# A change to a kernel

A Trainium2 kernel in raw Bass. Each change is traced through the code before it is run; then its result is given, and at the end why.

## The inputs

From the reference program:

~~~python
D_MODEL = 1024
BATCH = 1
SEQ = 256
DEPTH = 1
N_META = 16
S5_GROUP = 16
S5_GROUPS = 32
S5_WIDTH = S5_GROUP * S5_GROUPS
S5_STATE = 64
DT_MIN = 0.001
DT_MAX = 0.1
HG_HEADS = 4
HG_HEAD_DIM = 128
HG_WIDTH = HG_HEADS * HG_HEAD_DIM
CHUNK = 64
N_BRANCH = 2
IN_WIDTH = S5_WIDTH + 4 * HG_WIDTH + N_BRANCH * D_MODEL
IN_SPLITS = (S5_WIDTH, S5_WIDTH + HG_WIDTH, S5_WIDTH + 2 * HG_WIDTH,
             S5_WIDTH + 3 * HG_WIDTH, S5_WIDTH + 4 * HG_WIDTH)
N_EXPERTS = 32
TOP_K = 4
D_EXPERT = D_MODEL
SWIGLU_ALPHA = 1.702
SWIGLU_LIMIT = 7.0
MOE_BLOCK = 256
EPS = 1e-6
kernel_name = "hybrid_s5_hgrn2_moe_meta"
~~~

The reference program's inputs, by name, type and shape:

~~~text
x: float32 [1, 256, 1024]
meta_tokens: float32 [16, 1024]
norm1_gain: float32 [1, 1024]
w_in: float32 [1, 1024, 4608]
s5_lambda_re: float32 [1, 32, 64]
s5_lambda_im: float32 [1, 32, 64]
s5_log_dt: float32 [1, 32]
s5_b_re: float32 [1, 32, 64, 16]
s5_b_im: float32 [1, 32, 64, 16]
s5_c_re: float32 [1, 32, 16, 64]
s5_c_im: float32 [1, 32, 16, 64]
s5_d: float32 [1, 32, 16]
s5_w_glu: float32 [1, 512, 512]
hgrn_lb_logits: float32 [2, 512]
hgrn_norm_gain: float32 [1, 512]
w_branch_s5: float32 [1, 512, 1024]
w_branch_hgrn: float32 [1, 512, 1024]
w_out: float32 [1, 1024, 1024]
norm2_gain: float32 [1, 1024]
w_router: float32 [1, 1024, 32]
b_router: float32 [1, 32]
w_gate_up: float32 [1, 32, 1024, 2048]
b_gate_up: float32 [1, 32, 2048]
w_down: float32 [1, 32, 1024, 1024]
b_down: float32 [1, 32, 1024]
final_norm_gain: float32 [1024]
~~~

## The kernel

This version passes the check below. Parts that the changes do not touch are left out, as marked.

~~~python
from contextlib import ExitStack
import numpy as np
import concourse.bass as bass
from concourse import mybir
F32 = mybir.dt.float32
I32 = mybir.dt.int32
U32 = mybir.dt.uint32
ALU = mybir.AluOpType
ACT = mybir.ActivationFunctionType
AX = mybir.AxisListType.X
P = 128
META, SEQ = 16, 256
TOK = META + SEQ
D = 1024
KD = D // P
W5 = 512
KW = W5 // P
HEADS = 4
STATES = 32 * 64
ST = STATES // P
TT = SEQ // P
E = 32
TOPK = 4
SLOTS = 64
EXTRA = 20
ITEMS = E + EXTRA
UP, DOWN = 4, 2
PIECES = UP + DOWN
PC = 4096
PLACES = 10
HEAD, ROUND = 2, 5
HOME = [4, 5, 2, 3, 8, 9, 6, 7, 0, 1]
RING = 8
EPS = 1e-6
LIMIT = 7.0
LEVELS = [64, 32, 16, 8, 4, 2, 1]
MAGIC = 1.5 * 2.0 ** 23
TWO_PI = 6.2831850
GELU_C = 2 * 0.7978845608028654
C_ID, C_TRI, C_MASK = 0, P, 2 * P
C_T = C_MASK + len(LEVELS) * 64
C_IE = C_T + TOK
C_IS = C_IE + E
C_GC = C_IS + SLOTS
C_GB = C_GC + 4
C_PI = C_GB + 2
C_SEL = C_PI + 1
C_ALL = C_SEL + META
# ... lines 49 to 68 left out
def build(nc, a, out):
    with ExitStack() as ctx:
        def sb(name, shape, dt=F32):
            return ctx.enter_context(nc.sbuf_tensor(name, shape, dt))
        def sem(name):
            return ctx.enter_context(nc.semaphore(name))
# ... lines 75 to 89 left out
        idx = sb("idx", [1, ITEMS + 4], I32)
        def at(t, lo, *dims):
            n = int(np.prod(dims))
            v = t[:, lo:lo + n]
            if len(dims) == 1:
                return v
            names = "abcd"[:len(dims)]
            return v.rearrange("p (%s) -> p %s" % (" ".join(names), " ".join(names)),
                               **{k: d for k, d in zip(names, dims)})
        gatesf, w_mix = mixed[:, 0:2 * KD * SEQ], mixed[:, 2 * KD * SEQ:14336]
        gates = gatesf.rearrange("p (a b) -> p a b", a=2 * KD)
        BEYOND = 6144
        def home(place, n=1):
            if HOME[place] < RING:
                return ringf[:, HOME[place] * PC:(HOME[place] + n) * PC]
            lo = BEYOND + (HOME[place] - RING) * PC
            return mixed[:, lo:lo + n * PC]
# ... lines 107 to 128 left out
        NT = TOK
        work = [at(ringf, B0 + i * NT, NT) for i in range(17)]
        turns, rnd, frac = work[0:2], work[2:4], work[4:6]
# ... lines 132 to 176 left out
        gt = at(mixed, 2048, 512)
        sgm = at(mixed, 2560, 512)
# ... lines 179 to 186 left out
        ysl = at(mixed, 5632, 512)
# ... lines 188 to 193 left out
        ps = [ctx.enter_context(nc.psum_tensor(f"ps{i}", [P, 512], F32)) for i in range(8)]
# ... lines 195 to 199 left out
        cnt, cx, first = (rout[0:E, 348 + j:349 + j] for j in range(3))
# ... lines 201 to 206 left out
        half = rout[0:1, 636:638]
# ... lines 208 to 213 left out
        for n in """consts xload0 xload1 meta rows ident_in gain1_in gain1_turned gain1_ready s5rows bload cload glu_w branch5_w branchh_w out_w expert_rows
# ... lines 215 to 226 left out
                    pick_ready gathered xg_ready gate_in gate_sg h_done
                    ct_mm ct_ready ysl_ready comb0 comb1 added1 piece_used w_last xgs_ready xg_turned
                    grow_in down_bias last_sum
                    acol dch ach w_gate w_up ohb_ready h_turned hT_ready w_pickw var_in root_out""".split():
            s[n] = sem(n)
        landed = [sem(f"landed{i}") for i in range(PLACES)]
        x_d = a["x"].rearrange("b (t p) d -> p (b t) d", p=P)
        win_d = a["w_in"].rearrange("l (k p) n -> p (l k) n", p=P)
        gu_d = a["w_gate_up"].rearrange("l e (i p u j) n -> p (l e i) u (j n)", i=UP // 2, p=P, u=2)
        gu2_d = a["w_gate_up"].rearrange("l e (i p j) n -> p (l e i) (j n)", i=UP // 2, p=P)
        dn_d = a["w_down"].rearrange("l e (i p q) n -> p (l e i) (q n)", i=DOWN, p=P)
        GROUPS = [0, 2, 1, 3, 4, 5, 6, 7, 8]
        NG = len(GROUPS)
        V_GROUP = 3
        SUM_PARTS = (NG, 0)
        PROJ = [(n, m) for n in range(NG) for m in range(3 if GROUPS[n] == V_GROUP else 4)]
        PROJ.insert(PROJ.index((V_GROUP + 1, 1)), SUM_PARTS)
        LOOP_TILES = [(2, 1), (2, 1), (2, 1), (1, 2), (2, 1), (2, 1), (2, 1), (2, 0)]
        def load_piece(q, e, r):
            i, place = r % PIECES, r % PLACES
            if i < UP:
                q.dma_start(home(place).rearrange("p (a n) -> p a n", a=1), gu_d[:, bass.ds(e * (UP // 2) + i // 2, 1), i % 2, :])\
                    .then_inc(landed[place], 16)
            else:
                q.dma_start(home(place).rearrange("p (a n) -> p a n", a=1), dn_d[:, bass.ds(e * DOWN + (i - UP), 1), :])\
                    .then_inc(landed[place], 16)
        def load_pair(q, e, r):
            i, place = r % PIECES, r % PLACES
            q.dma_start(home(place, 2).rearrange("p (a n) -> p a n", a=1), gu2_d[:, bass.ds(e * (UP // 2) + i // 2, 1), :])\
                .then_inc(landed[place], 16)
        def in_pair(r):
            return False
        def landings(r):
            alone = [n for n in range(r % PLACES, r + 1, PLACES) if not (in_pair(n) and n % 2)]
            per_round = [n for n in range(PLACES, PLACES + ROUND * PIECES)
                         if n % PLACES == r % PLACES and not (in_pair(n) and n % 2)]
            return len(alone), len(per_round)
        block = ctx.enter_context(nc.Block())
        @block.sync
        def _(sp):
            for t in range(TT):
                sp.dma_start(x[:, t, :], x_d[:, t, :]).then_inc(s["xload%d" % t], 16)
            for n in range(NG):
                if n >= 2:
                    sp.wait_ge(s["proj"], 1 + max(q for q, tile in enumerate(PROJ) if tile[0] == n - 2))
                g = GROUPS[n]
                sp.dma_start(win[n % 2], win_d[:, :, g * 512:(g + 1) * 512]).then_inc(s["win%d" % (n % 2)], 16)
                if n == 0:
                    sp.dma_start(bre, a["s5_b_re"].rearrange("l (i g) p h -> (g p) (l i) h", g=2)).then_inc(s["bload"], 16)
                    sp.dma_start(bim, a["s5_b_im"].rearrange("l (i g) p h -> (g p) (l i) h", g=2)).then_inc(s["bload"], 16)
                    sp.dma_start(cn[:, 0], a["s5_c_re"].rearrange("l (t g) h p -> (g h) (l t) p", t=4)).then_inc(s["cload"], 16)
                    sp.dma_start(cn[:, 1], a["s5_c_im"].rearrange("l (t g) h p -> (g h) (l t) p", t=4)).then_inc(s["cload"], 16)
# ... lines 279 to 282 left out
                if n == 5:
                    sp.dma_start(w_bh, a["w_branch_hgrn"].rearrange("l (k p) n -> p (l k) n", p=P)).then_inc(s["branchh_w"], 16)
            sp.wait_ge(s["proj"], len(PROJ))
            sp.dma_start(w_out, a["w_out"].rearrange("l (k p) n -> p (l k) n", p=P)).then_inc(s["out_w"], 16)
            sp.wait_ge(s["o_mm"], 1)
# ... lines 288 to 301 left out
                             a["b_gate_up"].rearrange("l e n -> (l e) n")[:, D * h + 512 * b:D * h + 512 * b + 512])\
                    .then_inc(s["expert_rows"], 16)
            load_piece(sp, 0, 5)
            sp.wait_ge(s["ysl_ready"], 1)
            for h in range(2):
                sp.dma_start(ysl[SLOTS * h:SLOTS * h + E, :],
                             a["b_down"].rearrange("l e n -> (l e) n")[:, 512 * h:512 * h + 512]).then_inc(s["down_bias"], 16)
            sp.wait_ge(s["wo_mm"], 5)
            for r in (6, 8, 9):
                load_piece(sp, 1, r)
            for r in range(PLACES, PLACES + ROUND * PIECES):
                sp.wait_ge(s["piece_used"], r - PLACES + 1)
                load_piece(sp, r // PIECES, r)
            sp.wait_ge(s["idx_ready"], 1)
            rounds = sp.value_load(idx[0:1, ITEMS + 2:ITEMS + 3], min_val=(E - HEAD) // ROUND, max_val=(ITEMS - HEAD) // ROUND)
            def load_more(q, lo, hi):
                e = None
                for r in range(lo, hi):
                    if e is None or r % PIECES == 0:
                        e = sp.value_load(idx[0:1, bass.ds(q * ROUND + r // PIECES, 1)], min_val=0, max_val=E - 1)
                    if not in_pair(r):
                        sp.wait_ge(s["piece_used"], q * (ROUND * PIECES) + (r - PLACES + 1))
                        load_piece(sp, e, r)
                    elif r % 2 == 0:
                        sp.wait_ge(s["piece_used"], q * (ROUND * PIECES) + (r - PLACES + 2))
                        load_pair(sp, e, r)
            with sp.Fori(1, rounds) as q:
                load_more(q, PLACES, PLACES + ROUND * PIECES)
            load_more(rounds, PLACES, HEAD * PIECES)
            sp.wait_ge(s["piece_used"], rounds * (ROUND * PIECES) + (HEAD * PIECES - PLACES + 1))
            sp.dma_start(fgain, a["final_norm_gain"].rearrange("(o n) -> o n", o=1).to_broadcast([P, D])).then_inc(s["lastgain"], 16)
            for t in range(TT):
                sp.wait_ge(s["w_last"], t + 1)
                sp.dma_start(out.rearrange("b (t p) d -> p (b t) d", p=P)[:, t, :], x2[:, t, :]).then_inc(s["out_stored"], 16)
            sp.wait_ge(s["out_stored"], 16 * TT)
        @block.gpsimd
        def _(pool):
            nc.gpsimd.memset(ones[:, :], 1.0).then_inc(s["ones_set"], 1)
            pr = lambda n, k: a[n].rearrange("l (k p) -> (l k) p", p=P)
            pool.dma_start(xm[:, :], a["meta_tokens"]).then_inc(s["meta"], 16)
            pool.dma_start(prow[0:8, :], pr("norm2_gain", 8)).then_inc(s["rows"], 16)
            pool.dma_start(prow[8:16, :], pr("hgrn_lb_logits", 8)).then_inc(s["rows"], 16)
            pool.dma_start(prow[16:20, :], pr("hgrn_norm_gain", 4)).then_inc(s["rows"], 16)
            pool.dma_start(grow[:, :], a["norm2_gain"].rearrange("l (i c) -> (l i) c", c=4 * P)).then_inc(s["grow_in"], 16)
            pool.dma_start(prow[20:24, :], a["s5_d"].rearrange("l (k g) h -> (l k) (g h)", k=4)).then_inc(s["rows"], 16)
        @block.scalar
        def _(act):
            n_ach = [0]
            def link(ins):
                n_ach[0] += 1
                ins.then_inc(s["ach"], 1)
                act.wait_ge(s["ach"], n_ach[0])
            def f(o, i, fn, **k):
                return nc.scalar.activation(o, i, fn, **k)
            act.dma_start(small[0:ST, 0:2], a["s5_log_dt"].rearrange("l (i g) -> (l i) g", g=2)).then_inc(s["s5rows"], 16)
            act.dma_start(cst[:, 0:P], a["shape_consts"][:, 0:P]).then_inc(s["ident_in"], 16)
# ... lines 358 to 361 left out
            def root(n, v):
                act.wait_ge(s["var_in"], n)
                f(v, v, ACT.Sqrt).then_inc(s["root_out"], 1)
# ... lines 365 to 369 left out
            link(f(xmn, xm[:, :], ACT.Square, accum_out=small[0:META, 8:9]))
            f(small[0:META, 8:9], small[0:META, 8:9], ACT.Sqrt, scale=1.0 / D, bias=zero_c[0:META, 2:3]).then_inc(s["root_out"], 1)
            act.wait_ge(s["inv_m"], 1)
            f(xmn, xm[:, :], ACT.Identity, scale=small[0:META, 9:10]).then_inc(s["xm_ready"], 1)
            act.wait_ge(s["gain1_ready"], 1)
            act.wait_ge(s["turned_x"], TT)
# ... lines 376 to 378 left out
            act.wait_ge(s["s5r_ang"], 1)
            f(s5r[:, 6, :], s5r[:, 5, :], ACT.Sin, scale=TWO_PI).then_inc(s["s5r_sin"], 1)
            f(s5r[:, 7, :], s5r[:, 5, :], ACT.Sin, scale=TWO_PI / 2).then_inc(s["s5r_sin"], 1)
            act.wait_ge(s["s5r_v"], 1)
            f(s5r[:, 4, :], s5r[:, 2, :], ACT.Exp).then_inc(s["s5r_exp"], 1)
            def turns_of(i):
                if i >= 2:
                    act.wait_ge(s["rounded"], i - 1)
                link(f(turns[i % 2], steps, ACT.Identity, scale=s5c[:, 1, i:i + 1]))
                f(rnd[i % 2], turns[i % 2], ACT.Identity, bias=zero_c[:, 3:4]).then_inc(s["ph"], 1)
            def sines_of(i):
                act.wait_ge(s["rounded"], i + 1)
                if i >= 2:
                    act.wait_ge(s["xs5"], i - 1)
                if i >= 1:
                    act.wait_ge(s["sines"], i)
                link(f(absf, frac[i % 2], ACT.Abs))
                f(sinT[i % 2], frac[i % 2], ACT.Sin, scale=-TWO_PI)
                f(cosT[i % 2], absf, ACT.Sin, scale=-TWO_PI, bias=zero_c[:, 1:2]).then_inc(s["sines"], 1)
            n_proj = [0]
            def proj_copy(dst, rows=P):
                n = n_proj[0]
                n_proj[0] += 1
                act.wait_ge(s["proj"], n + 1)
                f(dst, ps[n % 2][0:rows, 0:dst.free_size()], ACT.Copy).then_inc(s["proj_free"], 1)
            dsts = [uT[:, m, :] for m in range(4)]
            dsts += [kT[:, m, :] for m in range(4)] + [qT[:, m, :] for m in range(4)]
# ... lines 406 to 408 left out
            def next_proj(n=1):
                for _ in range(n):
                    d = dsts.pop(0)
                    proj_copy(*d) if isinstance(d, tuple) else proj_copy(d)
# ... lines 413 to 426 left out
            for i in range(ST):
# ... lines 428 to 443 left out
                if i == ST - 2:
# ... lines 445 to 450 left out
                    link(last)
            f(sg, qT, ACT.Sigmoid).then_inc(s["q_sig"], 1)
            f(osg, ogT[:, :, :], ACT.Sigmoid).then_inc(s["og_sig"], 1)
            f(bT, kT, ACT.Ln).then_inc(s["logf"], 1)
            next_proj(LOOP_TILES[-1][0] - 1)
            f(kc.rearrange("p (a n) -> p a n", a=KW), kT[:, :, META:TOK], ACT.Identity, scale=-1.0, bias=ones[:, 0:1])
            act.wait_ge(s["logf"], 1)
            f(kT[:, :, 0:META], kT[:, :, 0:META], ACT.Identity, scale=-1.0, bias=ones[:, 0:1]).then_inc(s["kc_ready"], 1)
            def decay_exp(n):
                act.wait_ge(s["decay_in"], n + 1)
                f(dec[n % 2], dec[n % 2], ACT.Exp).then_inc(s["decay_out"], 1)
# ... lines 462 to 466 left out
            act.wait_ge(s["gelu_in"], 1)
            f(yt, yt, ACT.Sigmoid, scale=GELU_C).then_inc(s["gelu_sig"], 1)
            decay_exp(1)
            act.wait_ge(s["og_gated"], 1)
# ... lines 471 to 482 left out
            while dsts:
                next_proj()
            act.wait_ge(s["proj_free"], len(PROJ))
            for b in range(4):
                f(gates[:, 4 * b:4 * b + 4, :], gates[:, 4 * b:4 * b + 4, :], ACT.Sigmoid).then_inc(s["gate_sig"], 1)
            act.wait_ge(s["o_mm"], 1)
            for b in range(2):
                f(o2[:, 512 * b:512 * b + 512], ps[4 + b][:, :], ACT.Square).then_inc(s["o2_ready"], 1)
            act.wait_ge(s["ms_mm"], 1)
            f(rms[:, 0:8], ps[7][:, 0:8], ACT.Sqrt, scale=1.0 / P, bias=zero_c[:, 2:3]).then_inc(s["rms_out"], 1)
            def lay_sum(n, t, lo, hi, bank):
                act.wait_ge(s["sum_turned"], n)
                f(sumT[:, lo:hi, t * P:(t + 1) * P], ps[bank][:, 0:(hi - lo) * P].rearrange("p (a n) -> p a n", a=hi - lo), ACT.Copy)\
                    .then_inc(s["sumT_ready"], 1)
            def normed(t):
                act.wait_ge(s["inv_ready"], t + 1)
                f(x2[:, t, :], x[:, t, :], ACT.Identity, scale=small[:, 34 + t:35 + t]).then_inc(s["x2_ready"], 1)
            lay_sum(1, 0, 0, 4, 4)
            root(3, small[:, 32:33])
# ... lines 502 to 507 left out
            normed(1)
            act.wait_ge(s["logits_in"], TT)
            for t in range(TT):
                f(ex[t], lg[t], ACT.Exp, bias=nmx[t]).then_inc(s["exped"], 1)
            nc.scalar.preload_act_table(ACT.Sigmoid)
            def lay_gathered(w, bank):
                act.wait_ge(s["gathered"], w + 1)
                f(xgS, ps[bank][:, :], ACT.Copy).then_inc(s["xgs_ready"], 1)
            lay_gathered(0, 6)
            act.wait_ge(s["count_ready"], 1)
            n_items = act.value_load(idx[0:1, ITEMS:ITEMS + 1], min_val=E, max_val=ITEMS)
            def combine_parts(w):
                act.wait_ge(s["ct_mm"], w + 1)
                f(ctr, ps[3][:, 0:SEQ], ACT.Copy).then_inc(s["ct_ready"], 1)
            combine_parts(0)
            with act.Fori(0, n_items) as w:
                act.wait_ge(s["gate_in"], w + 1)
                f(sgm, gt, ACT.Sigmoid, scale=1.702).then_inc(s["gate_sg"], 1)
                lay_gathered(w + 1, 2)
                combine_parts(w + 1)
                act.wait_ge(s["piece_used"], (w + 1) * PIECES)
                f(ysl, ps[2][:, :], ACT.Copy).then_inc(s["ysl_ready"], 1)
            nc.scalar.preload_act_table(ACT.Sqrt)
            act.wait_ge(s["added1"], n_items + 1)
            for t in range(TT):
                act.wait_ge(s["last_sum"], t + 1)
                link(f(squares, x[:, t, :], ACT.Square, accum_out=small[:, 40 + t:41 + t]))
                f(small[:, 40 + t:41 + t], small[:, 40 + t:41 + t], ACT.Sqrt, scale=1.0 / D, bias=zero_c[:, 2:3])\
                    .then_inc(s["root_out"], 1)
        @block.tensor
        def _(pe):
            def mm(o, l, r, start, stop):
                return nc.tensor.matmul(o, l, r, start=start, stop=stop, skip_group_check=True)
            def tr(o, i, n=P):
                return nc.tensor.transpose(o, i, ident[0:n, 0:n])
            def keep_warm(n, bank=2):
                for _ in range(n):
                    mm(ps[bank][:, 0:P], ones[:, :], ones[:, :], True, True)
            pe.wait_ge(s["ones_set"], 1)
            keep_warm(14, 7)
# ... lines 548 to 561 left out
            def proj_tile(n, m):
                q = n_proj[0]
                n_proj[0] += 1
                if (n, m) == SUM_PARTS:
                    pe.wait_ge(s["proj_free"], PROJ.index((V_GROUP, 2)) + 1)
                    mm(ps[q % 2][0:META, :], cst[:, C_SEL:C_SEL + META], v_parts, True, True).then_inc(s["proj"], 1)
                    return
                g = GROUPS[n]
# ... lines 570 to 585 left out
            def bu(p):
                if p >= 1:
                    pe.wait_ge(s["bu_free"], 2 * p)
                for c in range(2):
                    for j in range(2):
                        i = 2 * p + j
                        r = 32 * (i % 4)
                        last = mm(ps[2 + 2 * j + c][:, 0:TOK], blk[r:r + 32, c, i // 4, :], uT[r:r + 32, i // 4, :], True, True)
                last.then_inc(s["bu"], 1)
            def y_of(t):
                pe.wait_ge(s["xs5"], 4 * t + 4)
                if t == 0:
                    pe.wait_ge(s["c_laid"], 1)
                for c in range(2):
                    for j in range(4):
                        r = 32 * j
                        o = ps[6 + t // 2][r:r + 32, (t % 2) * SEQ:(t % 2 + 1) * SEQ]
                        last = mm(o, blk[:, 2 + c, t, r:r + 32], (xre, xim)[c][(4 * t + j) % 8], c == 0, c == 1)
                last.then_inc(s["ysum"], 1)
            keep_warm(3, 7)
            tiles = list(PROJ)
            def project(n=1):
                for _ in range(n):
                    proj_tile(*tiles.pop(0))
# ... lines 610 to 661 left out
            def level(n):
                m = LEVELS[n]
                pe.wait_ge(s["level_in"], n + 1)
                if n >= 2:
                    pe.wait_ge(s["level_used"], n - 1)
                for j in range(8):
                    col = qk[:, j * P:(j + 1) * P]
                    right = col.rearrange("p (b m) -> p b m", m=2 * m)[:, :, m:2 * m]
                    last = mm(ps[2 + n % 2][:, j * 64:(j + 1) * 64], col, right, j == 0, j == 7)
                last.then_inc(s["level_mm"], 1)
            def glu(b):
                for m in (2 * b, 2 * b + 1):
                    for k in range(KW):
                        last = mm(ps[6 + b][:, (m % 2) * SEQ:(m % 2 + 1) * SEQ], w_glu[:, k, m * P:(m + 1) * P], g5[:, k, :],
                                  k == 0 and m % 2 == 0, k == KW - 1)
                return last
# ... lines 678 to 710 left out
            def branch(br, b):
                w, y = ((w_b5, y5), (w_bh, yh))[br]
                for j in range(2):
                    m = 2 * b + j
                    for k in range(KW):
                        last = mm(ps[4 * br + b][:, j * SEQ:(j + 1) * SEQ], w[:, k, m * P:(m + 1) * P], y[:, k, :],
                                  k == 0 and j == 0, k == KW - 1)
                    last.then_inc(s["br_mm"], 1)
            pe.wait_ge(s["branch5_w"], 16)
            pe.wait_ge(s["y5_ready"], 1)
            pe.wait_ge(s["proj_free"], len(PROJ))
            pe.wait_ge(s["level_used"], 7)
            branch(0, 0)
# ... lines 724 to 736 left out
            for b in range(4):
                branch(1, b)
            def times_w_out(t, lo, hi, bank):
                for k in range(KD):
                    if t == 0 and lo == 0 and k % 2 == 0:
                        pe.wait_ge(s["mrg_ready"], k // 2 + 1)
                    last = mm(ps[bank][:, 0:hi - lo], mrg[:, k, t * P:(t + 1) * P], w_out[:, k, lo:hi], k == 0, k == KD - 1)
                last.then_inc(s["wo_mm"], 1)
            def turn_sum(n, t, lo, hi, bank):
                pe.wait_ge(s["mixed"], n)
                for k in range(lo, hi):
                    last = tr(ps[bank][:, (k - lo) * P:(k - lo + 1) * P], x[:, t, k * P:(k + 1) * P])
                last.then_inc(s["sum_turned"], 1)
            def logits(t, lo, hi, ready):
                pe.wait_ge(s["sumT_ready"], ready)
                for k in range(lo, hi):
                    last = mm(ps[(1, 5)[t]][:, 0:E], sumT[:, k, t * P:(t + 1) * P], wrt[:, k, :], k == 0, k == KD - 1)
                return last
            def gather_part(t):
                for h in range(2):
                    last = mm(ps[6][SLOTS * h:SLOTS * (h + 1), :], pick[:, t, :], x2[:, t, 512 * h:512 * h + 512],
                              t == 0, t == TT - 1)
                return last
# ... lines 760 to 772 left out
            pe.wait_ge(s["mask_ready"], 1)
            mm(ps[1][:, 64:64 + E], tri, mask[0], True, True).then_inc(s["rank_mm"], 1)
            turn_sum(5, 1, 6, 8, 4)
            logits(1, 4, 6, 4)
# ... lines 777 to 783 left out
            mm(ps[5][:, 64:64 + E], tri, mask[1], True, False)
            mm(ps[5][:, 64:64 + E], ones[:, :], mask[0], False, True).then_inc(s["rank_mm"], 1)
            for t in range(TT):
                last = mm(ps[3][0:E, 0:1], mask[t], ones[:, 0:1], t == 0, t == TT - 1)
            last.then_inc(s["rank_mm"], 1)
            keep_warm(4)
            pe.wait_ge(s["pick_ready"], 1)
            pe.wait_ge(s["x2_ready"], 2)
            gather_part(1).then_inc(s["gathered"], 1)
            keep_warm(4)
            def slots_in_rows():
                pe.wait_ge(s["slot_ready"], 1)
                for t in range(TT):
                    tr(ps[7][0:E, t * P:(t + 1) * P], slot[t])
                    last = tr(ps[7][0:E, (2 + t) * P:(3 + t) * P], wt[t])
                last.then_inc(s["tr_mm"], 1)
                pe.wait_ge(s["cnt_ready"], 1)
                mm(ps[3][0:E, 1:2], tri[0:E, 0:E], cx, True, True)
                mm(ps[3][0:1, 2:3], ones[0:E, 0:1], cx, True, True).then_inc(s["start_mm"], 1)
            def further_items():
                pe.wait_ge(s["oh_ready"], 1)
                further = oh[:, E:ITEMS]
                for t in range(TT):
                    o = ps[6][:, P * t:P * (t + 1)]
                    mm(o[:, 0:EXTRA], slT[:, t * P:(t + 1) * P], further, True, False)
                    mm(o[:, 0:EXTRA], neg, ohc, False, True)
                    mm(o[:, 64:64 + EXTRA], wtT[:, t * P:(t + 1) * P], further, True, True)
                mm(ps[7][0:1, 0:EXTRA], cst[0:E, C_PI:C_PI + 1], further, True, True).then_inc(s["item_mm"], 1)
            def gather(w, bank):
                pe.wait_ge(s["pick_ready"], w + 1)
                for t in range(TT):
                    for h in range(2):
                        last = mm(ps[bank][SLOTS * h:SLOTS * (h + 1), :], pick[:, t, :], x2[:, t, 512 * h:512 * h + 512],
                                  t == 0, t == TT - 1)
                last.then_inc(s["gathered"], 1)
            def turn_gathered(w, bank):
                pe.wait_ge(s["xgs_ready"], w + 1)
                for j in range(4):
                    last = tr(ps[bank][:, j * P:(j + 1) * P], xgS.rearrange("p (c j) -> p j c", j=4)[:, j, :])
                last.then_inc(s["xg_turned"], 1)
            def turn_last(w1):
                pe.wait_ge(s["w_pickw"], w1)
                for t in range(TT):
                    last = tr(ps[3][:, t * P:(t + 1) * P], pickw[:, t, :, :].rearrange("p a b -> p (a b)"))
                last.then_inc(s["ct_mm"], 1)
            def add_last(w):
                pe.wait_ge(s["ct_ready"], w + 1)
                pe.wait_ge(s["ysl_ready"], w + 1)
                pe.wait_ge(s["added1"], w + 1)
                for t, sm in ((0, "comb0"), (1, "comb1")):
                    for b in range(2):
                        hs = slice(SLOTS * b, SLOTS * (b + 1))
                        last = mm(ps[(6, 4)[t] + b][:, :], ctr[hs, t * P:(t + 1) * P], ysl[hs, :], True, True)
                    last.then_inc(s[sm], 1)
            turn_gathered(0, 7)
            pe.wait_ge(s["expert_rows"], 64)
            def item(m, q=None):
                w = m if q is None else pe.snap(q * ROUND + m)
                on = (lambda v: v) if q is None else pe.snap
                def place(i):
                    r = m * PIECES + i
                    if not (in_pair(r) and r % 2):
                        first, more = landings(r)
                        pe.wait_ge(landed[r % PLACES], 16 * first if q is None else q * (16 * more) + 16 * first)
                    return home(r % PLACES)
                pe.wait_ge(s["xg_ready"], w + 1)
                pe.wait_ge(s["ohb_ready"], w + 1)
                for b in range(2):
                    for h in range(2):
                        rows = slice(E * (2 * b + h), E * (2 * b + h + 1))
                        last = mm(ps[b][SLOTS * h:SLOTS * (h + 1), :], ohb[rows, :], bgu[rows, :], True, False)
                last.then_inc(s["ohb_used"], 1)
                for i in range(UP):
                    piece = place(i).rearrange("p (j h b n) -> p j b h n", j=2, h=2, b=2)
                    for j in range(2):
                        for b in range(2):
                            for h in range(2):
                                last = mm(ps[b][SLOTS * h:SLOTS * (h + 1), :], xgT[:, i % 2, j, i // 2, :], piece[:, j, b, h, :],
                                          False, i == UP - 1 and j == 1)
                    last.then_inc(s["piece_used"], 1)
                    if m == 0 and i == 0:
                        slots_in_rows()
                    if m == 0 and i == 2:
                        further_items()
                if m == 0:
                    turn_last(1)
                    pe.wait_ge(s["down_bias"], 32)
                add_last(w)
                gather(on(w + 1), 2)
                pe.wait_ge(s["h_done"], w + 1)
                for c in range(4):
                    last = tr(ps[3][:, c * P:(c + 1) * P], up.rearrange("p (c q) -> p q c", q=4)[:, c, :])
                last.then_inc(s["h_turned"], 1)
                turn_gathered(on(w + 1), 1)
                pe.wait_ge(s["hT_ready"], w + 1)
                for i in range(DOWN):
                    piece = place(UP + i)
                    for c in range(4):
                        for h in range(2):
                            last = mm(ps[2][SLOTS * h:SLOTS * (h + 1), :], hT[:, c, i, :],
                                      piece[:, c * D + 512 * h:c * D + 512 * h + 512], i == 0 and c == 0, i == DOWN - 1 and c == 3)
                    last.then_inc(s["piece_used"], 1)
                    if i == 0:
                        turn_last(on(w + 2))
            for m in range(HEAD):
                item(m)
            pe.wait_ge(s["count_ready"], 1)
            n_rounds = pe.value_load(idx[0:1, ITEMS + 2:ITEMS + 3], min_val=(E - HEAD) // ROUND, max_val=(ITEMS - HEAD) // ROUND)
            with pe.Fori(0, n_rounds) as q:
                for m in range(HEAD, HEAD + ROUND):
                    item(m, q)
            add_last(n_rounds * ROUND + HEAD)
        @block.vector
        def _(dve):
            n_dch = [0]
            V = nc.vector
            def link(ins):
                n_dch[0] += 1
                ins.then_inc(s["dch"], 1)
                dve.wait_ge(s["dch"], n_dch[0])
            def tt(o, i0, i1, op):
                return V.tensor_tensor(out=o, in0=i0, in1=i1, op=op)
            def ts(o, i, s1, s2, op0, op1=None):
                return V.tensor_scalar(o, i, s1, s2, op0, op1) if op1 is not None else V.tensor_scalar(o, i, s1, None, op0)
            def stt(o, i0, sc, i1, op0, op1):
                return V.scalar_tensor_tensor(out=o, in0=i0, scalar=sc, in1=i1, op0=op0, op1=op1)
            def wide(col, n):
                return col.unsqueeze(2).to_broadcast([col.shape[0], col.shape[1], n])
            MU, AD, SU = ALU.mult, ALU.add, ALU.subtract
            V.memset(zero_c[:, 0:1], 0.0)
            V.memset(zero_c[:, 2:3], EPS)
            V.memset(zero_c[:, 3:4], MAGIC)
            link(V.memset(zero_c[:, 1:2], float(np.float32(np.pi / 2))))
            for t in range(TT):
                dve.wait_ge(s["xload%d" % t], 16)
                link(V.tensor_tensor_reduce((xs, xs2)[t], x[:, t, :], x[:, t, :], 1.0, 0.0, MU, AD, small[:, 4 + t:5 + t]))
                ts(small[:, 4 + t:5 + t], small[:, 4 + t:5 + t], 1.0 / D, EPS, MU, AD).then_inc(s["var_in"], 1)
            for t in range(TT):
                dve.wait_ge(s["root_out"], t + 1)
                link(V.reciprocal(small[:, 6 + t:7 + t], small[:, 4 + t:5 + t]))
                ts((xs, xs2)[t], x[:, t, :], small[:, 6 + t:7 + t], None, MU).then_inc(s["xs_ready"], 1)
            dve.wait_ge(s["gain1_turned"], 1)
            V.tensor_copy(gain1, ps[6][:, 0:8]).then_inc(s["gain1_ready"], 1)
            dve.wait_ge(s["root_out"], 3)
            V.reciprocal(small[0:META, 9:10], small[0:META, 8:9]).then_inc(s["inv_m"], 1)
            R = lambda j: s5r[:, j, :]
# ... lines 930 to 950 left out
            link(ts(R(5), R(3), float(1 / (2 * np.pi)), 0.5, MU, ALU.min))
            ts(R(5), R(5), -0.5, None, ALU.max).then_inc(s["s5r_ang"], 1)
            dve.wait_ge(s["s5r_exp"], 2)
            dve.wait_ge(s["s5r_sin"], 2)
# ... lines 955 to 993 left out
            def mark(ins):
                n_dch[0] += 1
                ins.then_inc(s["dch"], 1)
                return n_dch[0]
            def after(n):
                dve.wait_ge(s["dch"], n)
            def fraction(i):
                dve.wait_ge(s["ph"], i + 1)
                if i >= 2:
                    dve.wait_ge(s["sines"], i - 1)
                stt(frac[i % 2], rnd[i % 2], MAGIC, turns[i % 2], SU, SU).then_inc(s["rounded"], 1)
            fraction(0)
            dve.wait_ge(s["b_turned"], 1)
# ... lines 1007 to 1063 left out
            def level_decay(n):
                m = LEVELS[n]
                b = bc.rearrange("p (c m) -> p c m", m=2 * m)
                d = dec[n % 2].rearrange("p (c m) -> p c m", m=2 * m)
                mid = b[:, :, m - 1:m].to_broadcast([P, 1024 // (2 * m), m])
                tt(d[:, :, 0:m], mid, b[:, :, 0:m], SU)
                tt(d[:, :, m:2 * m], b[:, :, m:2 * m], mid, SU).then_inc(s["decay_in"], 1)
            qf = qT.rearrange("p a b -> p (a b)")
            stf = stot.rearrange("p a b -> p (a b)")
            def level_products(n):
                m = LEVELS[n]
                dve.wait_ge(s["decay_out"], n + 1)
                if n >= 1:
                    dve.wait_ge(s["level_mm"], n)
                g3 = lambda t: t.rearrange("p (c m) -> p c m", m=2 * m)
                tt(g3(qk)[:, :, 0:m], g3(dec[n % 2])[:, :, 0:m], g3(kc)[:, :, 0:m], MU)
                tt(g3(qk)[:, :, m:2 * m], g3(dec[n % 2])[:, :, m:2 * m], g3(qf)[:, :, m:2 * m], MU)\
                    .then_inc(s["level_in"], 1)
# ... lines 1082 to 1152 left out
            def merge(br, b):
                dve.wait_ge(s["gate_sig"], 2 * br + 2)
                dve.wait_ge(s["br_mm"], 8 * br + 2 * b + 2)
                return tt((mrg[:, 2 * b:2 * b + 2, :], gates[:, KD + 2 * b:KD + 2 * b + 2, :])[br],
                          ps[4 * br + b][:, :].rearrange("p (a n) -> p a n", a=2),
                          gates[:, br * KD + 2 * b:br * KD + 2 * b + 2, :], MU)
# ... lines 1159 to 1170 left out
            for b in range(4):
                link(merge(1, b))
                tt(mrg[:, 2 * b:2 * b + 2, :], mrg[:, 2 * b:2 * b + 2, :], gates[:, KD + 2 * b:KD + 2 * b + 2, :], AD)\
                    .then_inc(s["mrg_ready"], 1)
            V.memset(ysl, 0.0).then_inc(s["ysl_ready"], 1)
            V.memset(pickw, 0.0)
            V.memset(neg, -float(SLOTS))
# ... lines 1178 to 1185 left out
            V.tensor_copy(idx[0:1, 0:E], iota_e[0:1, :])
            def expert_of(w):
                return V.tensor_copy(ohb, oh_all[:, bass.ds(w, 1)].to_broadcast([P, SLOTS]))
            expert_of(0).then_inc(s["ohb_ready"], 1)
            def add_mixers(n, t, lo, hi, bank):
                dve.wait_ge(s["wo_mm"], n)
                tt(x[:, t, lo:hi], ps[bank][:, 0:hi - lo], x[:, t, lo:hi], AD).then_inc(s["mixed"], 1)
            def second_norm(t):
                link(V.tensor_tensor_reduce(x2[:, t, :], x[:, t, :], x[:, t, :], 1.0, 0.0, MU, AD, small[:, 32 + t:33 + t]))
                ts(small[:, 32 + t:33 + t], small[:, 32 + t:33 + t], 1.0 / D, EPS, MU, AD).then_inc(s["var_in"], 1)
            def inverse(t):
                dve.wait_ge(s["root_out"], 4 + t)
                V.reciprocal(small[:, 34 + t:35 + t], small[:, 32 + t:33 + t]).then_inc(s["inv_ready"], 1)
            def chosen(t):
                dve.wait_ge(s["inv_ready"], t + 1)
                dve.wait_ge(s["logit_mm"], t + 1)
                link(stt(lg[t], ps[(1, 5)[t]][:, 0:E], small[:, 34 + t:35 + t], brt, MU, AD))
                link(V.max(mx[t], lg[t]))
                link(V.max_index(ix[:, t, :], mx[t], lg[t]))
                link(V.tensor_copy(ixf[t], ix[:, t, 0:TOPK]))
                hit = at(rout, 640 + P * t, TOPK, E)
                link(tt(hit, iota_e.unsqueeze(1).to_broadcast([P, TOPK, E]), ixf[t].unsqueeze(2).to_broadcast([P, TOPK, E]), ALU.is_equal))
                V.tensor_reduce(mask[t], hit.rearrange("p k e -> p e k"), AX, AD).then_inc(s["mask_ready"], 1)
                ts(nmx[t], mx[t][:, 0:1], -1.0, None, MU).then_inc(s["logits_in"], 1)
            def slots_of(t):
                link(stt(slot[t], mask[t], 4096.0, ps[(1, 5)[t]][:, 64:64 + E], MU, AD))
                return ts(slot[t], slot[t], -4096.0, None, AD)
            def pick_part(t, w):
                return ts(pick[:, t, :], iota_s, islot[:, t, bass.ds(w, 1)], None, ALU.is_equal)
            def picks(w):
                pick_part(0, w)
                return pick_part(1, w)
# ... lines 1218 to 1239 left out
            link(slots_of(1))
            pick_part(1, 0).then_inc(s["pick_ready"], 1)
            both = range(TT)
            dve.wait_ge(s["rank_mm"], 3)
# ... lines 1244 to 1254 left out
            for t in both:
                last = ts(wt[t], ex[t], den[t], None, MU)
            last.then_inc(s["slot_ready"], 1)
            def take_gathered(w, bank):
                dve.wait_ge(s["xg_turned"], w + 1)
                tt(xgT.rearrange("p b j h n -> p (b j h) n"), ps[bank][:, :].rearrange("p (a n) -> p a n", a=KD),
                   wide(gain_x, SLOTS), MU).then_inc(s["xg_ready"], 1)
            def add_item(w):
                for t in range(TT):
                    dve.wait_ge(s[("comb0", "comb1")[t]], w + 1)
                    for b in range(2):
                        last = tt(x[:, t, 512 * b:512 * b + 512], ps[(6, 4)[t] + b][:, :], x[:, t, 512 * b:512 * b + 512], AD)
                last.then_inc(s["added1"], 1)
            take_gathered(0, 7)
            dve.wait_ge(s["slot_ready"], 1)
            for t in range(TT):
                last = V.tensor_copy(pickw[:, t, :, 0:E], wt[t].unsqueeze(1).to_broadcast([P, 2, E]))
            last.then_inc(s["w_pickw"], 1)
            dve.wait_ge(s["start_mm"], 1)
            V.tensor_copy(first, ps[3][0:E, 1:2])
            link(ts(half[:, 0:1], ps[3][0:1, 2:3], 1.0 / ROUND, 0.4, MU, AD))
            link(ts(half[:, 0:1], half[:, 0:1], MAGIC, None, AD))
            link(ts(half[:, 0:1], half[:, 0:1], MAGIC, None, SU))
            ts(idx[0:1, ITEMS + 2:ITEMS + 3], half[:, 0:1], float((E - HEAD) // ROUND), None, AD)
            ts(idx[0:1, ITEMS:ITEMS + 1], half[:, 0:1], float(ROUND), float(E), MU, AD).then_inc(s["count_ready"], 1)
            js, ja, jb = (j3[:, EXTRA * k:EXTRA * (k + 1)] for k in range(3))
            link(ts(js, iota_e[0:E, 0:EXTRA], first, None, SU))
            ts(ja, js, 0.0, None, ALU.is_ge)
            link(ts(jb, js, cx, None, ALU.is_lt))
            link(tt(oh[:, E:ITEMS], ja, jb, MU))
            for g in range(1, 4):
                V.tensor_copy(oh_up[g - 1][:, E:ITEMS], oh[:, E:ITEMS])
            link(ts(js, js, 1.0, None, AD))
            tt(ohc, js, oh[:, E:ITEMS], MU)
            dve.wait_ge(s["tr_mm"], 1)
            V.tensor_copy(slT, ps[7][0:E, 0:SEQ])
            V.tensor_copy(wtT, ps[7][0:E, SEQ:2 * SEQ]).then_inc(s["oh_ready"], 1)
            dve.wait_ge(s["oh_ready"], 1)
            def add_item(w):
                for t in range(TT):
                    dve.wait_ge(s[("comb0", "comb1")[t]], w + 1)
                    for b in range(2):
                        last = tt(x[:, t, 512 * b:512 * b + 512], ps[(6, 4)[t] + b][:, :], x[:, t, 512 * b:512 * b + 512], AD)
                last.then_inc(s["added1"], 1)
            dve.wait_ge(s["item_mm"], 1)
            V.tensor_copy(idx[0:1, E:ITEMS], ps[7][0:1, 0:EXTRA]).then_inc(s["idx_ready"], 1)
            for t in range(TT):
                V.tensor_copy(islot[:, t, E:ITEMS], ps[6][:, P * t:P * t + EXTRA])
                last = V.tensor_copy(iwt[:, t, E:ITEMS], ps[6][:, P * t + 64:P * t + 64 + EXTRA])
            last.then_inc(s["added1"], 1)
            dve.wait_ge(s["added1"], 1)
            n_items = dve.value_load(idx[0:1, ITEMS:ITEMS + 1], min_val=E, max_val=ITEMS)
            with dve.Fori(0, n_items) as w:
                picks(w + 1).then_inc(s["pick_ready"], 1)
                dve.wait_ge(s["piece_used"], w * PIECES + UP)
                pair = [ps[b][:, :].rearrange("p (f g) -> p g f", g=2) for b in range(2)]
                for b in range(2):
                    last = ts(gt[:, 256 * b:256 * (b + 1)], pair[b][:, 0, :], LIMIT, None, ALU.min)
                last.then_inc(s["gate_in"], 1)
                for b in range(2):
                    last = ts(up[:, 256 * b:256 * (b + 1)], pair[b][:, 1, :], LIMIT, -LIMIT, ALU.min, ALU.max)
                last.then_inc(s["w_gate"], 1)
                dve.wait_ge(s["w_gate"], w + 1)
                stt(up, up, 1.0, gt, AD, MU).then_inc(s["w_up"], 1)
                dve.wait_ge(s["w_up"], w + 1)
                dve.wait_ge(s["gate_sg"], w + 1)
                tt(up, up, sgm, MU).then_inc(s["h_done"], 1)
                dve.wait_ge(s["h_turned"], w + 1)
                V.tensor_copy(hT, ps[3][:, :].rearrange("p (a b c) -> p a b c", a=4, b=2)).then_inc(s["hT_ready"], 1)
                dve.wait_ge(s["ct_mm"], w + 1)
                for t in range(TT):
                    for h in range(2):
                        last = ts(pickw[:, t, h, :], iota_s, islot[:, t, bass.ds(w, 1)], iwt[:, t, bass.ds(w, 1)],
                                  ALU.is_equal, MU)
                last.then_inc(s["w_pickw"], 1)
                take_gathered(w + 1, 1)
                add_item(w)
                dve.wait_ge(s["ohb_used"], w + 1)
                expert_of(w + 1).then_inc(s["ohb_ready"], 1)
            for t in range(TT):
                dve.wait_ge(s[("comb0", "comb1")[t]], n_items + 1)
                for b in range(2):
                    last = tt(x[:, t, 512 * b:512 * b + 512], ps[(6, 4)[t] + b][:, :], x[:, t, 512 * b:512 * b + 512], AD)
                last.then_inc(s["last_sum"], 1)
            dve.wait_ge(s["last_sum"], TT)
            dve.wait_ge(s["lastgain"], 16)
            for t in range(TT):
                dve.wait_ge(s["root_out"], 6 + t)
                link(V.reciprocal(small[:, 42 + t:43 + t], small[:, 40 + t:41 + t]))
                stt(x2[:, t, :], x[:, t, :], small[:, 42 + t:43 + t], fgain, MU, MU).then_inc(s["w_last"], 1)
_INS = ["x", "meta_tokens", "norm1_gain", "w_in", "s5_lambda_re", "s5_lambda_im", "s5_log_dt", "s5_b_re",
        "s5_b_im", "s5_c_re", "s5_c_im", "s5_d", "s5_w_glu", "hgrn_lb_logits", "hgrn_norm_gain", "w_branch_s5",
        "w_branch_hgrn", "w_out", "norm2_gain", "w_router", "b_router", "w_gate_up", "b_gate_up", "w_down",
        "b_down", "final_norm_gain"]
def kernel(**inputs):
    import concourse.bacc as bacc
    from concourse.bass_utils import run_bass_kernel_spmd
    nc = bacc.Bacc("TRN2", target_bir_lowering=False, num_devices=1)
    arrays = {n: np.ascontiguousarray(inputs[n]) for n in _INS}
    arrays["shape_consts"] = shape_constants()
    feeds, views = {}, {}
    for n, v in arrays.items():
        feeds[f"in_{n}"] = v
        views[n] = nc.dram_tensor(f"in_{n}", v.shape, mybir.dt.from_np(v.dtype), kind="ExternalInput").ap()
    out = nc.dram_tensor("out_0", (1, SEQ, D), F32, kind="ExternalOutput").ap()
# ... lines 1360 to 1363 left out
~~~

## The check

Each version is built for the chip and then run in the instruction-level simulator with its race detector on. The run must end, and the outputs must be finite and agree with the reference within bounds. A version can fail by a data race, a semaphore race, a deadlock, NaN or inf, wrong values, a read of memory that it has not written, or a refusal by the build. The simulator fills memory that was never written with NaN and refuses most reads of bytes that still belong to an earlier tile.

## Change 1, to the kernel above

~~~diff
--- before.py
+++ after.py
@@ -254,13 +254,19 @@
             i, place = r % PIECES, r % PLACES
             q.dma_start(home(place, 2).rearrange("p (a n) -> p a n", a=1), gu2_d[:, bass.ds(e * (UP // 2) + i // 2, 1), :])\
                 .then_inc(landed[place], 16)
+        ALONE = PLACES + ROUND * PIECES
         def in_pair(r):
-            return False
-        def landings(r):
-            alone = [n for n in range(r % PLACES, r + 1, PLACES) if not (in_pair(n) and n % 2)]
-            per_round = [n for n in range(PLACES, PLACES + ROUND * PIECES)
-                         if n % PLACES == r % PLACES and not (in_pair(n) and n % 2)]
-            return len(alone), len(per_round)
+            return r % PIECES < UP
+        def landing(r, q, last):
+            turns = 16 * (r // PLACES + 1)
+            if q is None:
+                return turns
+            if r % 2 == 0:
+                return q * (16 * ROUND * PIECES // PLACES) + turns
+            if in_pair(r) and not (last and r >= ALONE - UP):
+                return None
+            before = 16 * (ALONE // PLACES)
+            return q * 16 + (before + 16 if r >= ALONE - UP else before)
         block = ctx.enter_context(nc.Block())
         @block.sync
         def _(sp):
@@ -314,19 +320,21 @@
                 load_piece(sp, r // PIECES, r)
             sp.wait_ge(s["idx_ready"], 1)
             rounds = sp.value_load(idx[0:1, ITEMS + 2:ITEMS + 3], min_val=(E - HEAD) // ROUND, max_val=(ITEMS - HEAD) // ROUND)
-            def load_more(q, lo, hi):
+            def load_more(q, lo, hi, last=False):
                 e = None
                 for r in range(lo, hi):
                     if e is None or r % PIECES == 0:
                         e = sp.value_load(idx[0:1, bass.ds(q * ROUND + r // PIECES, 1)], min_val=0, max_val=E - 1)
-                    if not in_pair(r):
+                    if not in_pair(r) or (last and r >= ALONE - UP):
                         sp.wait_ge(s["piece_used"], q * (ROUND * PIECES) + (r - PLACES + 1))
                         load_piece(sp, e, r)
                     elif r % 2 == 0:
                         sp.wait_ge(s["piece_used"], q * (ROUND * PIECES) + (r - PLACES + 2))
                         load_pair(sp, e, r)
-            with sp.Fori(1, rounds) as q:
-                load_more(q, PLACES, PLACES + ROUND * PIECES)
+            last_round = sp.snap(rounds - 1)
+            with sp.Fori(1, last_round) as q:
+                load_more(q, PLACES, ALONE)
+            load_more(last_round, PLACES, ALONE, True)
             load_more(rounds, PLACES, HEAD * PIECES)
             sp.wait_ge(s["piece_used"], rounds * (ROUND * PIECES) + (HEAD * PIECES - PLACES + 1))
             sp.dma_start(fgain, a["final_norm_gain"].rearrange("(o n) -> o n", o=1).to_broadcast([P, D])).then_inc(s["lastgain"], 16)
@@ -520,13 +528,18 @@
                 act.wait_ge(s["ct_mm"], w + 1)
                 f(ctr, ps[3][:, 0:SEQ], ACT.Copy).then_inc(s["ct_ready"], 1)
             combine_parts(0)
-            with act.Fori(0, n_items) as w:
+            with act.Fori(0, act.snap(n_items - 1)) as w:
                 act.wait_ge(s["gate_in"], w + 1)
                 f(sgm, gt, ACT.Sigmoid, scale=1.702).then_inc(s["gate_sg"], 1)
                 lay_gathered(w + 1, 2)
                 combine_parts(w + 1)
                 act.wait_ge(s["piece_used"], (w + 1) * PIECES)
                 f(ysl, ps[2][:, :], ACT.Copy).then_inc(s["ysl_ready"], 1)
+            act.wait_ge(s["gate_in"], n_items)
+            f(sgm, gt, ACT.Sigmoid, scale=1.702).then_inc(s["gate_sg"], 1)
+            combine_parts(n_items)
+            act.wait_ge(s["piece_used"], n_items * PIECES)
+            f(ysl, ps[2][:, :], ACT.Copy).then_inc(s["ysl_ready"], 1)
             nc.scalar.preload_act_table(ACT.Sqrt)
             act.wait_ge(s["added1"], n_items + 1)
             for t in range(TT):
@@ -837,14 +850,15 @@
                     last.then_inc(s[sm], 1)
             turn_gathered(0, 7)
             pe.wait_ge(s["expert_rows"], 64)
-            def item(m, q=None):
+            def item(m, q=None, last_round=False):
                 w = m if q is None else pe.snap(q * ROUND + m)
+                last_item = last_round and m == HEAD + ROUND - 1
                 on = (lambda v: v) if q is None else pe.snap
                 def place(i):
                     r = m * PIECES + i
-                    if not (in_pair(r) and r % 2):
-                        first, more = landings(r)
-                        pe.wait_ge(landed[r % PLACES], 16 * first if q is None else q * (16 * more) + 16 * first)
+                    count = landing(r, q, last_round)
+                    if count is not None:
+                        pe.wait_ge(landed[r % PLACES], count)
                     return home(r % PLACES)
                 pe.wait_ge(s["xg_ready"], w + 1)
                 pe.wait_ge(s["ohb_ready"], w + 1)
@@ -869,12 +883,14 @@
                     turn_last(1)
                     pe.wait_ge(s["down_bias"], 32)
                 add_last(w)
-                gather(on(w + 1), 2)
+                if not last_item:
+                    gather(on(w + 1), 2)
                 pe.wait_ge(s["h_done"], w + 1)
                 for c in range(4):
                     last = tr(ps[3][:, c * P:(c + 1) * P], up.rearrange("p (c q) -> p q c", q=4)[:, c, :])
                 last.then_inc(s["h_turned"], 1)
-                turn_gathered(on(w + 1), 1)
+                if not last_item:
+                    turn_gathered(on(w + 1), 1)
                 pe.wait_ge(s["hT_ready"], w + 1)
                 for i in range(DOWN):
                     piece = place(UP + i)
@@ -885,13 +901,16 @@
                     last.then_inc(s["piece_used"], 1)
                     if i == 0:
                         turn_last(on(w + 2))
-            for m in range(HEAD):
+            for m in range(HEAD + ROUND):
                 item(m)
             pe.wait_ge(s["count_ready"], 1)
             n_rounds = pe.value_load(idx[0:1, ITEMS + 2:ITEMS + 3], min_val=(E - HEAD) // ROUND, max_val=(ITEMS - HEAD) // ROUND)
-            with pe.Fori(0, n_rounds) as q:
+            last_round = pe.snap(n_rounds - 1)
+            with pe.Fori(1, last_round) as q:
                 for m in range(HEAD, HEAD + ROUND):
                     item(m, q)
+            for m in range(HEAD, HEAD + ROUND):
+                item(m, last_round, True)
             add_last(n_rounds * ROUND + HEAD)
         @block.vector
         def _(dve):
@@ -1304,8 +1323,9 @@
             last.then_inc(s["added1"], 1)
             dve.wait_ge(s["added1"], 1)
             n_items = dve.value_load(idx[0:1, ITEMS:ITEMS + 1], min_val=E, max_val=ITEMS)
-            with dve.Fori(0, n_items) as w:
-                picks(w + 1).then_inc(s["pick_ready"], 1)
+            def one_item(w, last=False):
+                if not last:
+                    picks(w + 1).then_inc(s["pick_ready"], 1)
                 dve.wait_ge(s["piece_used"], w * PIECES + UP)
                 pair = [ps[b][:, :].rearrange("p (f g) -> p g f", g=2) for b in range(2)]
                 for b in range(2):
@@ -1327,10 +1347,16 @@
                         last = ts(pickw[:, t, h, :], iota_s, islot[:, t, bass.ds(w, 1)], iwt[:, t, bass.ds(w, 1)],
                                   ALU.is_equal, MU)
                 last.then_inc(s["w_pickw"], 1)
-                take_gathered(w + 1, 1)
+                if not last:
+                    take_gathered(w + 1, 1)
                 add_item(w)
-                dve.wait_ge(s["ohb_used"], w + 1)
-                expert_of(w + 1).then_inc(s["ohb_ready"], 1)
+                if not last:
+                    dve.wait_ge(s["ohb_used"], w + 1)
+                    expert_of(w + 1).then_inc(s["ohb_ready"], 1)
+            last_item = dve.snap(n_items - 1)
+            with dve.Fori(0, last_item) as w:
+                one_item(w)
+            one_item(last_item, True)
             for t in range(TT):
                 dve.wait_ge(s[("comb0", "comb1")[t]], n_items + 1)
                 for b in range(2):
~~~

### Trace

1. The hunks, in order.
   - `in_pair(r)` becomes `r % PIECES < UP`, and `landings` gives way to `landing(r, q, last)`. Both touch the ten `landed` semaphores.
   - `load_more` gains `last`. The sync loop runs `Fori(1, last_round)`, then one unrolled last round, then the two-piece tail. Ring homes are now written by `load_pair`.
   - Scalar loop: one trip fewer, and a tail without `lay_gathered` (sgm, ctr, ysl; banks 2 and 3).
   - Tensor `item`: `landing` counts. The last item drops `gather` (bank 2) and `turn_gathered` (bank 1). Items 0..6 are static, rounds 1..L-1 loop, and round L is unrolled.
   - Vector: the body becomes `one_item`. The last call drops `picks`, `take_gathered` and `expert_of` with its `ohb_used` wait.

2. Does a pair land in two adjacent homes? Pairs start at even r, so at an even place. `HOME = [4, 5, 2, 3, 8, 9, 6, 7, 0, 1]` gives (4,5), (2,3), (8,9), (6,7), (0,1), all adjacent. For place 4, `lo = BEYOND + 0` and 8192 columns reach 14336, the same span that places 4 and 5 held singly. Pair starts `r % 6` in {0, 2} are even r, and partners 1 and 3 are odd r. No pair straddles places 9 and 0.

3. Is the content the same? `gu_d` splits rows as (i p u j) with u=2 and j=2; `gu2_d` uses (i p j) with j=4. Row i·512 + p·4 + u·2 + j is the same row, so columns 0..4095 of a pair are u=0 and the rest u=1. The pair uses `i // 2`, which suits i=0 and i=2. PE reads `xgT[:, i % 2, j, i // 2, :]` unchanged.

4. Increments on `landed`. Pieces 0..9 and the static 10..39 load singly, so each place reaches 4 landings (64). In each looped round, r = 10..39 gives every even place three landings. Odd places get one each: r=11 (place 1), 17 (7), 23 (3), 29 (9), 35 (5). In the last round r=36..39 are single, so places 7 and 9 gain one more. The tail `load_more(rounds, PLACES, 12)` adds one at places 0 and 1.

5. Waits against those counts.
   - Static items, r=0..41: `16 * (r // 10 + 1)`. r=39 needs 64. r=40 and 41 need 80, met by round 1's r=10 and r=11, both single (10 % 6 = 4).
   - q=1, r=12: 48+32=80, the fifth at place 2. q=1, r=40: 48+80=128; place 0 has 4+3 and round 2's r=10 makes 8. Correct.
   - q=1, r=17: 16+64=80, the fifth at place 7. r=41: 16+80=96, the sixth at place 1, from round 2's r=11. Correct.
   - Odd pair members return None. PE has already waited on r-1, whose semaphore the pair increments, and that wait precedes on the same queue.
   - Last round, q=L: r=37 wants 16L+80; place 7 has 4+L after r=17 and 5+L after single r=37. r=39 at place 9 is alike, after r=29. r=35 wants 16L+64, which is 4+L. r=41 wants 16L+80; the tail's r=11 gives 5+L. Even r=36 and 38 count as before.

6. Can a wait be met by a different increment, or a home be overwritten early? A single load waits for `r - PLACES + 1` uses, a pair for `r - PLACES + 2`, so both pieces it overwrites have been consumed, and PE consumed them after their landing. Example: pair 26/27 waits for 18 uses, covering piece 17 in place 7. Hence no two DMAs on one `landed` semaphore are in flight together, the condition the Trainium skill's DMA page warns about. For odd places the next single comes after the former one was used: r=37 waits for 28 uses, past 17.

7. Does the sync queue block PE? Static r=39 needs 30 uses (items 0..4, whose pieces are below 30). Item 6's r=40 and 41 need round 1, which starts after `idx_ready`, supplied during item 0. Pair 12/13 of round 1 waits for 34 uses, pieces up to 33, all loaded. Last pair 32/33 needs 24 uses in its frame, pieces loaded before. Since `rounds >= 6`, L is at least 5 and `Fori(1, L)` is never empty. No cycle appears.

8. Item totals: PE runs 7 + 5(L-1) + 5 = 5·rounds + 2. `idx[ITEMS]` holds 5h+32 and rounds is h+6, so n_items = 5·rounds + 2. Scalar and vector run n_items-1 plus one. Indices: `last_round * 5 + 6` is at most 51, and the last `islot` index is n_items-1, at most 51.

9. `count_ready` is now waited for after seven items. Does any earlier PE write need it? Vector reads `ps[3]` for `first` and `half`, and PE rewrites bank 3 in `turn_last(1)` after `further_items`, which waits `oh_ready`. That is incremented after `count_ready` in vector order, and the linked waits on `half` follow the reads. The order stands.

10. The last item, w = n_items-1. Dropped waits: `pick_ready`, `xgs_ready`, `xg_turned`, `gathered`, `ohb_used`. Does the down product still find bank 2 free? Its last reader is scalar's `f(ysl, ps[2]...)` for item w-1, ended by `ysl_ready` = w+1, which `add_last(w)` waits for. Yes. Bank 1 is not rewritten after the gate product.

11. Bank 3 and the remaining counts there. The `up` transposes follow `add_last(w)`'s `ct_ready >= w+1`, so scalar has read the former turn. `turn_last(w+2)` waits `w_pickw >= w+2`: one initial increment plus w+1 from `one_item`, the last included. It makes `ct_mm` n_items+1, which `combine_parts(n_items)` waits for, giving `ct_ready` n_items+1. `ysl_ready` is 1 + n_items, and `added1` is 1 + n_items by the last `add_item`. The final `add_last(n_items)` asks exactly these, and comb0/comb1 reach n_items+1 for the vector tail.

12. Buffer reuse in the tails. Scalar's last `sgm` write follows `gate_in` n_items; the former `h_done` finished before vector passed `h_turned`, ahead of that increment. `ctr` is rewritten after `ct_mm`, whose transposes follow `add_last`'s matmuls in PE program order; the tensor engine page states matmuls start and complete in order. `ysl` is rewritten after `piece_used` n_items·6, later than its readers. `xgs_ready`, `xg_ready` and `ohb_ready` have no remaining waiter for n_items: PE's last `xg_ready` and `ohb_ready` waits ask n_items, met by item n_items-2's body plus the initial ones.

13. Does `fgain` collide with a pair? Its place is left out. Its wait is rounds·30+3, which is L's r=32 consumed, so pair 32/33 has landed by then; no later load touches places 2 or 3. The wait and the load order there match the single scheme. `x2` is rewritten after comb n_items+1, past every gather.

14. New expressions: `snap(rounds - 1)`, `snap(n_items - 1)`, `q * 48 + const`, `n_items * PIECES` have the kinds used by earlier `pe.snap` and `wait_ge` calls. The unrolled last round adds snaps on PE; a register limit cannot be settled from the printed lines.

15. Weighing: counts, overwrites and the shortened last item all balance, and no fault was met. The riskiest new access is PE's unwaited read of an odd pair member; it is closed by the even member's wait on the same semaphore the pair increments, and by `r - PLACES + 2` before overwriting. The version is expected to pass, with register pressure or an unseen alias as the residual risk.

Verdict before the run: it passes the check (chance of passing: 86 in 100).

### Result

The version deadlocked.

~~~text
DeadlockException: Deadlock detected!
simulate(): machine quiescent with 10 timeline(s) still parked — deadlock:
  The program has branches, so an instruction said to be still to come may never run.
  Core 0: PE is stuck at I-2165 (EventSemaphore, just before kernel.py:553): xg_ready (Sem217) is 1 and must be >= 2. Everything found on this core that adds to it has run; DVE I-4450 (TensorTensor, kernel.py:924) is the last in program order.
  Core 0: SP is stuck at I-117 (DMACopy, kernel.py:251): piece_used (Sem227) is 6 and must be >= 7. PE I-2178 (Matmult, kernel.py:553) would add 1, but comes 12 instructions after I-2165, where PE is stuck; 95 more instructions would add to it.
  Core 0: ACT is stuck at I-1193 (Activation, kernel.py:363): gate_in (Sem218) is 1 and must be >= 2. DVE I-4522 (TensorScalarPtr, kernel.py:926) adds 1 on each pass of its loop, and DVE is stuck in that loop at I-4521; 1 more instruction would add to it.
  Core 0: PL is stuck at I-4658 (EventSemaphore, just after kernel.py:354): barrier_Pool_Activation_PE_DVE_SP_gather (Sem96) is 0 and must be >= 4. SP I-4655 (Drain, just after kernel.py:343) would
~~~

## Why change 1 failed

Another version passed the same check. Against the failing version (the hunks that bear on the fault; 4 others are left out):

~~~diff
--- before.py
+++ after.py
@@ -1323,8 +1326,8 @@
             last.then_inc(s["added1"], 1)
             dve.wait_ge(s["added1"], 1)
             n_items = dve.value_load(idx[0:1, ITEMS:ITEMS + 1], min_val=E, max_val=ITEMS)
-            def one_item(w, last=False):
-                if not last:
+            def one_item(w, more=True):
+                if more:
                     picks(w + 1).then_inc(s["pick_ready"], 1)
                 dve.wait_ge(s["piece_used"], w * PIECES + UP)
                 pair = [ps[b][:, :].rearrange("p (f g) -> p g f", g=2) for b in range(2)]
@@ -1347,16 +1350,16 @@
                         last = ts(pickw[:, t, h, :], iota_s, islot[:, t, bass.ds(w, 1)], iwt[:, t, bass.ds(w, 1)],
                                   ALU.is_equal, MU)
                 last.then_inc(s["w_pickw"], 1)
-                if not last:
+                if more:
                     take_gathered(w + 1, 1)
                 add_item(w)
-                if not last:
+                if more:
                     dve.wait_ge(s["ohb_used"], w + 1)
                     expert_of(w + 1).then_inc(s["ohb_ready"], 1)
-            last_item = dve.snap(n_items - 1)
+            last_item = dve.value_load(idx[0:1, ITEMS + 1:ITEMS + 2], min_val=E - 1, max_val=ITEMS - 1)
             with dve.Fori(0, last_item) as w:
                 one_item(w)
-            one_item(last_item, True)
+            one_item(last_item, False)
             for t in range(TT):
                 dve.wait_ge(s[("comb0", "comb1")[t]], n_items + 1)
                 for b in range(2):
~~~

The fault is one Python name. `def one_item(w, last=False)` takes `last` as a flag, and its body assigns `last = ts(gt[:, 256 * b:256 * (b + 1)], pair[b][:, 0, :], LIMIT, None, ALU.min)`. The first `if not last:` still sees False and emits `picks(w + 1)`. The two later tests see an instruction object, evidently truthy, so the loop body is built without `take_gathered(w + 1, 1)` and without the `ohb_used` wait and `expert_of(w + 1)`.

Only `take_gathered(0, 7)`, before the loop, then adds to `xg_ready`. PE finishes item 0 (`piece_used` 6) and in item 1 waits for `xg_ready >= 2`. The message agrees: everything that adds to it has run, and the DVE loop holds no adder. DVE's second trip stops at I-4521, likely on `piece_used >= 10`; ACT waits for `gate_in >= 2`, SP for `piece_used >= 7`. `ohb_ready` would also have stopped at 1.

The repair's `more=True`, `if more:` and `one_item(last_item, False)` cure this: the flag is no longer reassigned. The rule comes from the code: a wait needs an instruction that increments. A chip would be harmed too, since the instructions are absent from the program; the Trainium skill's page on debugging hangs lists unsatisfiable semaphore waits as a cause. Not run there.

The trace in hindsight. Step 12 went wrong: "PE's last `xg_ready` and `ohb_ready` waits ask n_items, met by item n_items-2's body plus the initial ones." It assumed that the looped body still contains `take_gathered` and `expert_of`. Step 1 had already read the intent, "The last call drops", instead of evaluating the flag. The diff's context prints `last.then_inc(s["w_pickw"], 1)` directly above `if not last:`, and the kernel prints `last = ts(...)` three times earlier in that body, so one build-time walk of `one_item(w)` would have shown the skip. No step walked a vector trip in full.

Step 15's "all balance" falls with it; step 7's "No cycle appears" spoke of the sync queue, which is not what blocks PE here. Step 11's totals describe the intended program; this one never gets past item 1. The landing counts in steps 4 and 5 and the item total in step 8 recount correctly. Step 14 looked for risk in `snap`; the printed repair replaces the vector queue's `dve.snap(n_items - 1)` by a `value_load`, but the message does not blame it.

To carry over. When a loop body is turned into a function with a flag parameter, check whether the body assigns that name before a later test of it, and list which increments the looped call really emits at build time.
